# A change to a kernel

A Trainium2 kernel in Tile. Each change is traced through the code before it is run; then its result is given, and at the end why.

## The inputs

From the reference program:

~~~python
D_MODEL = 1024
BATCH = 1
SEQ = 1024
DEPTH = 1
DEC_BATCH = 1
DEC_SEQ = 64
PAST_LEN = 512
CHUNK = 64
Q_BLOCK = 128
EPS = 1e-6
MLA_HEADS = 4
Q_LORA = 384
KV_LORA = 256
QK_NOPE = 128
QK_ROPE = 64
QK_DIM = QK_NOPE + QK_ROPE
V_DIM = 128
ROPE_THETA = 10000.0
MLA_WIDTH = MLA_HEADS * V_DIM
GLA_HEADS = 4
GLA_DK = 64
GLA_DV = 128
GLA_GATE_RANK = 16
GLA_TAU = 16.0
GLA_WIDTH = GLA_HEADS * GLA_DV
MIX_WIDTH = MLA_WIDTH + GLA_WIDTH
IN_SPLITS = (Q_LORA, KV_LORA, QK_ROPE, GLA_HEADS * GLA_DK, GLA_HEADS * GLA_DK, GLA_WIDTH, GLA_GATE_RANK, GLA_WIDTH)
IN_COLS = Q_LORA + KV_LORA + QK_ROPE + 2 * GLA_HEADS * GLA_DK + GLA_WIDTH + GLA_GATE_RANK + GLA_WIDTH
D_FF = 4 * D_MODEL
kernel_name = 'hymba_mla_gla_adaln_stream_step'
_drawn_inputs = setup_inputs
def setup_inputs(seed: int = 0) -> dict:
    key = jax.random.key(seed)
    ks = jax.random.split(key, 28)
    def nrm(k, shape, s):
        return jax.random.normal(k, shape, jnp.float32) * s
    def gain(k, shape):
        return 1.0 + 0.02 * jax.random.normal(k, shape, jnp.float32)
    return {
        'x_prompt': nrm(ks[0], (BATCH, SEQ, D_MODEL), 1.0),
        'x_sample': nrm(ks[1], (DEC_BATCH, DEC_SEQ, D_MODEL), 1.0),
        'cache_mla_latent': nrm(ks[2], (DEPTH, DEC_BATCH, PAST_LEN, KV_LORA), 1.0),
        'cache_mla_krope': nrm(ks[3], (DEPTH, DEC_BATCH, PAST_LEN, QK_ROPE), 1.0),
        'state_gla': nrm(ks[4], (DEPTH, DEC_BATCH, GLA_HEADS, GLA_DK, GLA_DV), 1.0),
        'c_prompt': nrm(ks[5], (BATCH, D_MODEL), 1.0),
        'c_sample': nrm(ks[6], (DEC_BATCH, D_MODEL), 1.0),
        'w_ada': nrm(ks[7], (DEPTH, D_MODEL, 6 * D_MODEL), D_MODEL ** -0.5),
        'b_ada': nrm(ks[8], (DEPTH, 6 * D_MODEL), 0.02),
        'g_norm1': gain(ks[9], (DEPTH, D_MODEL)),
        'w_in': nrm(ks[10], (DEPTH, D_MODEL, IN_COLS), D_MODEL ** -0.5),
        'g_q_lora': gain(ks[11], (DEPTH, Q_LORA)),
        'w_uq': nrm(ks[12], (DEPTH, Q_LORA, MLA_HEADS * QK_DIM), Q_LORA ** -0.5),
        'g_kv_lora': gain(ks[13], (DEPTH, KV_LORA)),
        'w_ukv': nrm(ks[14], (DEPTH, KV_LORA, MLA_HEADS * (QK_NOPE + V_DIM)), KV_LORA ** -0.5),
        'g_q_head': gain(ks[15], (DEPTH, QK_DIM)),
        'g_k_head': gain(ks[16], (DEPTH, QK_DIM)),
        'w_gate_up': nrm(ks[17], (DEPTH, GLA_GATE_RANK, GLA_HEADS * GLA_DK), GLA_GATE_RANK ** -0.5),
        'b_gate_up': nrm(ks[18], (DEPTH, GLA_HEADS * GLA_DK), 0.1),
        'g_gla_out': gain(ks[19], (DEPTH, GLA_WIDTH)),
        'w_out': nrm(ks[20], (DEPTH, MIX_WIDTH, D_MODEL), MIX_WIDTH ** -0.5),
        'g_norm2': gain(ks[21], (DEPTH, D_MODEL)),
        'w_up': nrm(ks[22], (DEPTH, D_MODEL, D_FF), D_MODEL ** -0.5),
        'w_down': nrm(ks[23], (DEPTH, D_FF, D_MODEL), D_FF ** -0.5),
    }
def setup_inputs(seed=0):
    import zlib
    import numpy as np
    out = dict(_drawn_inputs(seed))
    spreads = {}
    factors = {'cache_mla_krope': 4.311,
     'g_norm1': 3.115,
     'g_q_lora': 24.199,
     'g_kv_lora': 7.148,
     'g_q_head': 25.071,
     'g_k_head': 23.158,
     'g_gla_out': 22.333,
     'g_norm2': 10.261}
    for name, (base, spread) in spreads.items():
        noise = np.random.default_rng([zlib.crc32(name.encode()), seed]).standard_normal(out[name].shape)
        drawn = base * np.exp(spread * noise) if base else spread * noise
        out[name] = __import__('jax').numpy.asarray(drawn.astype(out[name].dtype))
    for name, factor in factors.items():
        out[name] = (out[name] * factor).astype(out[name].dtype)
    return out
~~~

## The kernel

This version passes the check below. Parts that the changes do not touch are left out, as marked.

~~~python
from contextlib import ExitStack
import numpy as np
import concourse.bass as bass
import concourse.tile as tile
from concourse import mybir
from concourse.masks import make_identity
from concourse._compat import with_exitstack
F32 = mybir.dt.float32
F32R = mybir.dt.float32r
I32 = mybir.dt.int32
AF = mybir.ActivationFunctionType
ALU = mybir.AluOpType
# ... lines 13 to 15 left out
P = 128
D = 1024
# ... lines 18 to 26 left out
TILES = [(i * P, P) for i in range(8)] + [(SEQ, DEC)]
UNITS = [(0, 1), (2, 3), (4, 5), (6, 7), (8,)]
HT = TOK // 2
# ... lines 30 to 36 left out
def interleave(gens, rest=()):
# ... lines 38 to 41 left out
    while any(s not in rest for s in streams):
        able = [s for s in streams if s.cond is None or s.cond()]
# ... lines 44 to 57 left out
def layer(ctx: ExitStack, tc: tile.TileContext, I, O):
    nc = tc.nc
    ACT, DVE, POOL, PE, SP = nc.scalar, nc.vector, nc.gpsimd, nc.tensor, nc.sync
    const = ctx.enter_context(tc.tile_pool(reuse_waits="tile", name="const", bufs=1))
# ... lines 62 to 67 left out
    def tp_bank():
        return psT.tile([P, 512], F32, name="tp")
    def g_bank():
        return psG.tile([P, 512], F32, name="g")
    def mm3(out, ah, al, bh, bl, first, last, more=False):
        PE.matmul(out, lhsT=ah, rhs=bh, start=first, stop=False, skip_group_check=more)
        PE.matmul(out, lhsT=ah, rhs=bl, start=False, stop=False, skip_group_check=more)
        PE.matmul(out, lhsT=al, rhs=bh, start=False, stop=last, skip_group_check=more)
    def heads(ap):
        return ap.rearrange("p (h t) -> p h t", h=H)
    def split(hi, lo, src, eng):
        ACT.copy(hi, src)
        eng.tensor_tensor(out=lo, in0=src, in1=f32(hi), op=ALU.subtract)
    def sub(out, a, b, eng):
        eng.tensor_tensor(out=out, in0=a, in1=b, op=ALU.subtract)
    vs = const.tile([91, P], F32, name="vs")
    SP.dma_start(vs, I["vecs"])
    ident = const.tile([P, P], F32, name="ident")
    make_identity(nc, ident)
    mhalf = const.tile([P, 4], F32, name="mhalf")
    POOL.memset(mhalf, -0.5)
    scT = const.tile([P, KT, 32], F32, name="scT")
    POOL.memset(scT, 0.0)
    ones = const.tile([P, P], F32, name="ones")
    POOL.memset(ones, 1.0)
    def rstd(out, ss, n, w, inv, eps=EPS):
        POOL.tensor_scalar(out=out, in0=ss, scalar1=inv, scalar2=eps, op0=ALU.mult, op1=ALU.add)
        POOL.tensor_tensor(out=out, in0=out, in1=mhalf[:n, :w], op=ALU.pow)
    vT = const.tile([P, 91], F32, name="vT")
    pv = tp_bank()
    PE.transpose(pv[:, 0:91], vs, ident[:91, :91])
    DVE.tensor_copy(vT, pv[:, 0:91])
    cT, g1T, g2T, bT = vT[:, 0:16], vT[:, 16:24], vT[:, 24:32], vT[:, 32:80]
    gqlT, gkvT, gglT, gqhT, gkhT = vT[:, 80:83], vT[:, 83:85], vT[:, 85:89], vT[:, 89:90], vT[:, 90:91]
    tc.keep_in_program_order(ACT.activation(scT[:, :, 0:2], cT.rearrange("p (s k) -> p k s", s=2), AF.Silu))
    tc.keep_in_program_order(ACT.preload_act_table_set("natural_log_exp_and_others"))
    modT = const.tile([P, 6, KT, 2], F32, name="modT")
    G12 = const.tile([P, 2, KT, 2], F32, name="G12")
    kraw = const.tile([P, 13, 64], F32, name="kraw")
    mscq = const.tile([P, 9], F32, name="mscq")
    cq_d = dram.tile([P, 3, TOK], F32, name="cq_d")
    lat_d = dram.tile([P, 2, TOK], F32, name="lat_d")
    r_d = dram.tile([P, H, TOK], F32, name="r_d")
    mix_d = dram.tile([P, 8, TOK], F32, name="mix_d")
    u_d = dram.tile([7, 16, P, HT], F32, name="u_d")
    x2_d = dram.tile([P, 8, TOK], F32, name="x2_d")
    def mod_rows(m, k):
        return I["w_ada"][k * P:(k + 1) * P, m * D:(m + 1) * D]
    def mod_vec(m, wpool, tag, mpool, bank, ahead, was=None, after=3500):
        wait = 3500 if was is None else 1000
        was = dict(was or {})
        def load(k):
            was[k] = wpool.tile([P, D], F32, name=tag)
            SP.dma_start(was[k], mod_rows(m, k))
        for k in range(ahead):
            load(k)
        acc = None
        for k in range(KT):
            yield 0, wait, None
            wait = min(wait, after)
            if acc is None:
                acc = bank()
            for j in range(4):
                mm = PE.matmul(acc[32 * j:32 * j + 32, 0:256], lhsT=scT[:, k, :], rhs=was[k][:, 256 * j:256 * (j + 1)],
                               start=(k == 0), stop=(k == KT - 1), tile_position=(0, 32 * j))
                if not ahead:
                    tc.keep_in_program_order(mm)
            if k + ahead < KT and ahead:
                load(k + ahead)
            yield 500, 0, None
        ms = mpool.tile([P, 256], F32, name="lat", bufs=1)
        ACT.copy(ms, acc[:, 0:256])
        yield 0, 1000, None
        tp = tp_bank()
        for hf in range(2):
            PE.transpose(tp[:, hf * P:(hf + 1) * P], ms[:, hf * P:(hf + 1) * P], ident)
        src = tp[:, 0:256].rearrange("p (h j r) -> p j h r", h=2, r=32)[:, :, :, 0:2]
        bia = bT[:, 8 * m:8 * m + 8].rearrange("p (j h s) -> p j h s", h=2, s=1).broadcast_to([P, 4, 2, 2])
        DVE.tensor_tensor(out=modT[:, m].rearrange("p (j h) s -> p j h s", h=2), in0=src, in1=bia, op=ALU.add)
        if m in (1, 4):
            i, gT = (0, g1T) if m == 1 else (1, g2T)
            DVE.tensor_scalar(out=G12[:, i], in0=modT[:, m], scalar1=1.0, scalar2=None, op0=ALU.add)
            DVE.tensor_tensor(out=G12[:, i], in0=G12[:, i],
                              in1=gT.rearrange("p (k s) -> p k s", s=1).broadcast_to([P, KT, 2]), op=ALU.mult)
        yield 300, 0, None
    wctx = ctx.enter_context(ExitStack())
# ... lines 154 to 173 stand in the diff
            if u + 3 < len(units):
                load(u + 3)
            yield 0, 1500, None
        groups[key] = (wh, wl)
    done = set()
    def has(*keys):
        return lambda: all(k in done or k in groups for k in keys)
    hctx = ctx.enter_context(ExitStack())
    dp = hctx.enter_context(tc.tile_pool(reuse_waits="tile", name="dp", bufs=2, side="right"))
    hpool = hctx.enter_context(tc.tile_pool(reuse_waits="tile", name="hpool", bufs=1, side="right"))
    actx = ctx.enter_context(ExitStack())
    def attn_pool(name, bufs):
        return actx.enter_context(tc.tile_pool(reuse_waits="tile", name=name, bufs=bufs))
    gctx = ExitStack()
    gqkp = gctx.enter_context(tc.tile_pool(reuse_waits="tile", name="gqkp", bufs=1))
    ada = [hpool.tile([P, KT, D // 2], F32, name="ada", tag="hl"), gqkp.tile([P, KT, D // 2], F32, name="ada", tag="gqk")]
    h, gqk = {}, []
    def w_in_cols(a, b):
        return I["w_in"][:, a:b]
    GROUPS = [("A0", 704, 960), ("A1", 960, 1216), ("B1", 1480, 1744), ("B0", 1216, 1480), ("C0", 1744, 2000),
              ("C1", 2000, 2256), ("D1", 384, 704)]
# ... lines 195 to 201 stand in the diff
        wh, wl = groups[key]
        ms = slice(P * m, P * m + P)
        ps = mm_bank()
        for kt in range(KT):
            mm3(ps[:, :cn], wh[:, kt, ms], wl[:, kt, ms], h["h"][:, kt, c0:c0 + cn], h["l"][:, kt, c0:c0 + cn],
                kt == 0, kt == KT - 1)
            yield 480, 0, None
        return ps[:, :cn]
    def rows(key, off, n, w):
        wh, wl = groups[key]
        ps = mm_bank()
        for kt in range(KT):
            mm3(ps[:n, :w], h["h"][:, kt, off:off + n], h["l"][:, kt, off:off + n], wh[:, kt, :w], wl[:, kt, :w],
                kt == 0, kt == KT - 1)
            yield w * 1.25, 0, None
        return ps[:n, :w]
    with ExitStack() as sctx:
        xp = sctx.enter_context(tc.tile_pool(reuse_waits="tile", name="xp0", bufs=1))
        hf = xp.tile([P, KT, TOK], F32, name="hf")
        bcs = {}
        def load_x(c):
            c0, cn = CHUNKS[c]
            for k in (0, 4):
                SP.dma_start(hf[:, k:k + 4, c0:c0 + cn],
                             I["x_T"][k * P:(k + 4) * P, c0:c0 + cn].rearrange("(k p) n -> p k n", p=P))
        def load_mod(hf):
            for k in range(0, KT, 2):
                SP.dma_start(ada[hf][:, k:k + 2], I["w_ada"][k * P:(k + 2) * P, D + 512 * hf:D + 512 * hf + 512]
                             .rearrange("(k p) n -> p k n", p=P))
        raw0 = sctx.enter_context(tc.tile_pool(reuse_waits="tile", name="raw0", bufs=1))
        first = {}
        def load_first(hf):
            for j in range(2):
                t = (raw0 if hf == j == 0 else rawp).tile([P, 4, 256], F32, name="raw")
                for u in (2 * hf, 2 * hf + 1):
                    first[j, u] = t[:, 2 * (u - 2 * hf):2 * (u - 2 * hf) + 2]
                    _, a, b = GROUPS[j]
                    SP.dma_start(first[j, u], w_in_cols(a, b)[2 * u * P:2 * u * P + 2 * P].rearrange("(k p) n -> p k n", p=P))
        def split_first(hf, j):
            for u in (2 * hf, 2 * hf + 1):
                wh, wl = groups[GROUPS[j][0]]
                hi, lo, raw = wh[:, 2 * u:2 * u + 2], wl[:, 2 * u:2 * u + 2], first.pop((j, u))
                mm = ACT.copy(hi, raw)
                m2 = DVE.tensor_tensor(out=lo, in0=raw, in1=f32(hi), op=ALU.subtract)
                if hf == 0:
                    tc.keep_in_program_order(mm)
                    tc.keep_in_program_order(m2)
            done.add(f"half {hf} {j}")
        def first_groups():
            yield 0, 1000, has("mod 1 1")
            for j in range(2):
                split_first(1, j)
                yield 0, 700, None
        def scales(c, between=None):
            c0, cn = CHUNKS[c]
            sq = xp.tile([P, KT, 384], F32, name="sq")
            for k in (0, 4):
                mm = ACT.activation(sq[:, k:k + 4, :cn], hf[:, k:k + 4, c0:c0 + cn], AF.Square)
                if c == 0:
                    tc.keep_in_program_order(mm)
            yield 600, 1000, None
            for a, n in ((0, 2), (0, 1), (4, 2), (4, 1)) if c == 0 else ((0, 4), (0, 2), (0, 1)):
                mm = DVE.tensor_tensor(out=sq[:, a:a + n, :cn], in0=sq[:, a:a + n, :cn],
                                       in1=sq[:, a + n:a + 2 * n, :cn], op=ALU.add)
                if c == 0:
                    tc.keep_in_program_order(mm)
            yield 300, 1500 if c == 0 else 3000, None
            blocks = [(o, min(P, cn - o)) for o in range(0, cn, P)]
            pm = tp_bank()
            halves = (0, 4) if c == 0 else (0,)
            for j, (o, n) in enumerate(blocks):
                for k in halves:
                    mm = PE.matmul(pm[:n, j:j + 1], lhsT=sq[:, k, o:o + n], rhs=ones[:, 0:1], start=(k == 0),
                                   stop=(k == halves[-1]))
                    if c == 0:
                        tc.keep_in_program_order(mm)
            st = xp.tile([P, 3], F32, name="st", bufs=2)
            def pin(mm):
                if c == 0:
                    tc.keep_in_program_order(mm)
# ... lines 282 to 285 left out
            dg = xp.tile([P, 3, P], F32, name="dg")
            for j, (o, n) in enumerate(blocks):
                DVE.tensor_scalar(out=dg[:n, j, :n], in0=ident[:n, :n], scalar1=st[:n, j:j + 1], scalar2=None, op0=ALU.mult)
            yield 0, 1500 if c == 0 else 2000, None
            bcs[c] = g_bank()
            for j, (o, n) in enumerate(blocks):
                mm = PE.matmul(bcs[c][:, o:o + n], lhsT=ones[:n, :], rhs=dg[:n, j, :n], start=True, stop=True)
# ... lines 293 to 302 left out
        def normed(c):
            c0, cn = CHUNKS[c]
            bc = bcs.pop(c)
            for k in range(KT):
                yield 600, 0, has(f"mod 1 {k // 4}")
# ... lines 308 to 316 left out
        def start():
# ... lines 318 to 324 left out
            acc = g_bank()
            for j in range(2):
                groups[GROUPS[j][0]] = [wp.tile([P, 8, 256], F32R, name=n) for n in ("wh", "wl")]
# ... lines 328 to 336 left out
            yield 0, 0, has("mod 1 0")
# ... lines 338 to 349 left out
        def scale_rows(hf, acc, ks):
            for k in ks:
                for j in range(4):
                    mm = PE.matmul(acc[32 * j:32 * j + 32, 0:P], lhsT=scT[:, k, :], rhs=ada[hf][:, k, P * j:P * j + P],
# ... lines 354 to 356 left out
        def scale_end(hf, acc):
# ... lines 358 to 361 left out
            tp = tp_bank()
            mm = PE.transpose(tp[:, 0:P], ms, ident)
# ... lines 364 to 375 left out
        def scale():
            yield 0, 0, has("mod 1 0")
            acc = g_bank()
# ... lines 379 to 384 left out
        def shifts():
            yield 0, 1000, has("half 1 1", "h 1")
            load_x(2)
            yield from mod_vec(0, rawp, "raw", dp, mm_bank, 3, after=1500)
            sh = modT[:, 0]
            split(h["h"][:, :, TOK:], h["l"][:, :, TOK:], sh, DVE)
            done.add("shift")
            for c in range(3):
                c0, cn = CHUNKS[c]
                yield 2000, 0, has(f"qk {c}")
# ... lines 395 to 417 left out
        def qk():
            c0, cn = CHUNKS[0]
            banks = [(2 * g + m, g, m, mm_bank()[:, :cn]) for g in range(2) for m in range(2)]
            for hf in range(2):
                for i, g, m, ps in banks:
                    yield 0, 0, has(f"half {hf} {g}", f"h 0 {hf}")
                    wh, wl = groups[f"A{g}"]
                    ms = slice(P * m, P * m + P)
                    for kt in range(4 * hf, 4 * hf + 4):
                        mm3(ps, wh[:, kt, ms], wl[:, kt, ms], h["h"][:, kt, c0:c0 + cn], h["l"][:, kt, c0:c0 + cn],
                            kt == 0, kt == KT - 1)
                        yield 480, 0, None
                    if hf:
                        for a, b in pieces(c0, c0 + cn):
                            ACT.activation(qk_place((i + 2) % 4, a, b), ps[:, a - c0:b - c0], AF.Copy,
                                           scale=0.125 if g == 0 else 1.0)
            done.add("qk 0")
            for c, (c0, cn) in list(enumerate(CHUNKS))[1:]:
                for g in range(2):
                    yield 600, 1000, has(f"A{g}", f"h {c}", *(["shift"] if c == 2 else []))
                    scale = 0.125 if g == 0 else 1.0
                    for m in range(2):
                        ps = yield from columns(f"A{g}", m, c0, cn + (2 if c == 2 else 0))
                        r = 2 * (1 - g) + m
                        if c < 2:
                            for a, b in pieces(c0, c0 + cn):
                                ACT.activation(qk_place(r, a, b), ps[:, a - c0:b - c0], AF.Copy, scale=scale)
                            continue
                        add = xp.tile([P, 2], F32, name="add", bufs=2)
                        DVE.tensor_scalar(out=add, in0=ps[:, cn:], scalar1=scale, scalar2=None, op0=ALU.mult)
                        for s, a, b in spans(c):
                            ACT.activation(qk_place(r, a, b), ps[:, a - c0:b - c0], AF.Identity,
                                           bias=add[:, s:s + 1], scale=scale)
                        old = qk_place(r, 0, c0)
                        DVE.tensor_scalar(out=old, in0=old, scalar1=add[:, 0:1], scalar2=None, op0=ALU.add)
                    if c == 2:
                        done.add(f"end A{g}")
                done.add(f"qk {c}")
        weights = Stream(loader())
        interleave([start(), scale(), first_groups(), weights, shifts(), qk()], rest=(weights,))
    gqk = gqk[0]
    with gctx:
        big = gctx.enter_context(tc.tile_pool(reuse_waits="tile", name="big", bufs=1))
        gw = gctx.enter_context(tc.tile_pool(reuse_waits="tile", name="gw", bufs=2))
        sm = gctx.enter_context(tc.tile_pool(reuse_waits="tile", name="smg", bufs=2))
        gkv_bc = dp.tile([P, 256], F32, name="gkv_bc", bufs=1)
        past = {}
# ... lines 465 to 467 left out
        load_past(0, dp.tile([P, 256], F32, name="past", bufs=1))
# ... lines 469 to 480 left out
        indi = big.tile([P, 2], F32, name="indi")
        ACT.dma_start(indi, I["gla_ind"])
# ... lines 483 to 489 left out
        def main():
            yield 0, 0, has("B1")
            for c in range(3):
# ... lines 493 to 495 left out
                for part in (tl[:2], tl[2:]) if c < 2 else (tl,):
                    for i, off, n in part:
                        ps = yield from rows("B1", off, n, 264)
                        gvs[i] = gw.tile([P, 512], F32, name="gv", bufs=7)
                        gl = sm.tile([P, 16], F32, name="gl")
                        DVE.tensor_copy(gl[:n], ps[:, 248:264])
                        ACT.copy(gvs[i][:n, 264:512], ps[:, 0:248])
                        tp = tp_bank()
                        PE.transpose(tp[0:16, 0:n], gl[:n], ident[:n, :n])
                        DVE.tensor_copy(glr[0:16, off - c0:off - c0 + n], tp[0:16, 0:n])
                    t0, tn = part[0][1], sum(n for _, _, n in part)
                    for p in range(2):
                        z = g_bank()
                        PE.matmul(z[:, :tn], lhsT=wg[:, p * P:(p + 1) * P], rhs=glr[:, t0 - c0:t0 - c0 + tn],
# ... lines 510 to 512 left out
                        ACT.activation(a[:, :tn], a[:, :tn], AF.Exp, scale=-1.0)
# ... lines 514 to 520 left out
                for i, off, n in tl:
                    yield 0, 0, has("B0")
# ... lines 523 to 525 left out
            done.update(("end B0", "end B1"))
        def gate_cols():
            for g in range(2):
                yield 2000, 0, has(f"C{g}")
# ... lines 530 to 535 left out
                done.add(f"end C{g}")
        def latents():
            yield 2000, 0, has("D1")
            for i in (8, 0, 1, 2, 3, 4, 5, 6, 7):
# ... lines 540 to 556 left out
                while len(tails) > (0 if i == 7 else 1):
                    j, o2, n2, c2 = tails.pop(0)
                    tp = tp_bank()
                    for b in range(2):
                        PE.transpose(tp[:, b * P:b * P + n2], c2[:n2, b * P:(b + 1) * P], ident[:n2, :n2])
                    cl = dp.tile([P, 2, P], F32, name="cl", bufs=1)
                    for b in range(2):
                        ACT.activation(cl[:, b, :n2], tp[:, b * P:b * P + n2], AF.Copy, scale=gkvT[:, b:b + 1])
# ... lines 565 to 567 left out
            done.add("end D1")
        tails = []
        def gla():
            tails = []
            def begin(u):
                off, n = TILES[UNITS[u][0]]
                nt = len(UNITS[u])
                w = nt * n
# ... lines 576 to 578 left out
                def prep(hf):
# ... lines 580 to 584 left out
                    for r in range(2):
                        ACT.activation(dv[:, :, r], dv[:, :, r], AF.Exp, scale=(2 * r - 1) / 16.0)
                    kv = gqk[:, 4 * off:4 * off + 2 * (2 * w + hf)].rearrange("p (g z) -> p g z", g=2)[:, :, 0:2 * w]
                    DVE.tensor_tensor(out=dv, in0=dv, in1=kv.rearrange("p g (x s h) -> p s x g h", s=2, h=hf)[:, 0], op=ALU.mult)
                    return d
                pr = gw.tile([P, 2, 2 * P], F32, name="pr", bufs=1)
                DVE.tensor_tensor(out=pr[:, :, :w], in0=q, in1=k, op=ALU.mult)
                halves = [64 >> lv for lv in range(7) if 2 * (64 >> lv) <= n]
                ready = [prep(halves[0])]
                be = sm.tile([P, 2, 2], F32, name="be")
                DVE.tensor_scalar(out=be[:, :, :nt], in0=b.rearrange("p c (a t) -> p c a t", t=n)[:, :, :, n - 1],
                                  scalar1=1.0 / 16, scalar2=None, op0=ALU.mult)
                E1 = gw.tile([P, 2, 2 * P], F32, name="E1")
                ACT.activation(E1[:, :, :w], b, AF.Exp, scale=1.0 / 16)
                kk = gw.tile([P, 2, 2 * P], F32, name="kk", bufs=1)
                for p in range(2):
                    for a in range(nt):
                        ACT.activation(kk[:, p, n * a:n * a + n], b[:, p, n * a:n * a + n], AF.Exp, bias=be[:, p, a:a + 1],
                                       scale=-1.0 / 16)
                return q, k, prep, pr, halves, ready, E1, kk
            def state(i, n, a, E1, kt_, sb_old, sb_new):
                gv = gvs[i]
                sp = g_bank()
                for p in range(2):
                    PE.matmul(sp[:, 256 * p:256 * p + 256], lhsT=kt_[:n, P * p:P * p + P],
                              rhs=gv[:n, 256 * p:256 * p + 256], start=True, stop=True)
                for p in range(2):
                    for j in range(2):
                        ps, cs = slice(64 * j, 64 * j + 64), slice(P * j, P * j + P)
                        src = sp[ps, 256 * p + P * j:256 * p + P * j + P]
                        if i == 0:
                            ACT.copy(sb_new[ps, p, cs], src)
                        else:
                            DVE.scalar_tensor_tensor(out=sb_new[ps, p, cs], in0=sb_old[ps, p, cs],
                                                     scalar=E1[ps, p, n * a + n - 1:n * a + n], in1=src,
                                                     op0=ALU.mult, op1=ALU.add)
                if i >= 7:
                    dst = O["st_s"] if i == 8 else O["st_p"]
                    for p in range(2):
                        for j in range(2):
                            SP.dma_start(dst[2 * p + j], sb_new[64 * j:64 * j + 64, p, P * j:P * j + P])
            def out(i, n, a, qe, ST, sb_old):
                gv = gvs[i]
                o = mm_bank()
                for p in range(2):
                    if i != 0:
                        PE.matmul(o[:n, 256 * p:256 * p + 256], lhsT=qe[:, p, n * a:n * a + n], rhs=sb_old[:, p, :],
                                  start=True, stop=False)
                    for j in range(2):
                        hd = 2 * p + j
                        PE.matmul(o[:n, P * hd:P * hd + P], lhsT=ST[:n, a, hd, :n], rhs=gv[:n, P * hd:P * hd + P],
                                  start=(i == 0), stop=(i == 0 or j == 1))
                og = gw.tile([P, 512], F32, name="og", bufs=2)
                s4 = sm.tile([P, 8], F32, name="s4")
                for hd in range(H):
                    ACT.activation(og[:n, P * hd:P * hd + P], o[:n, P * hd:P * hd + P], AF.Square,
                                   accum_out=s4[:n, hd:hd + 1])
                rstd(s4[:n, 4:8], s4[:n, 0:4], n, 4, 1.0 / P)
                DVE.tensor_tensor(out=heads(og)[:n], in0=heads(o)[:n],
                                  in1=s4[:n, 4:8].rearrange("p (h t) -> p h t", t=1).broadcast_to([n, H, P]), op=ALU.mult)
                tails.append((TILES[i][0], n, og))
            def tail():
                off, n, og = tails.pop(0)
                tp = tp_bank()
                for hd in range(H):
                    PE.transpose(tp[:, P * hd:P * hd + n], og[:n, P * hd:P * hd + P], ident[:n, :n])
                mo = gw.tile([P, H, P], F32, name="mog", bufs=1)
                for hd in range(H):
                    ACT.activation(mo[:, hd, :n], tp[:, P * hd:P * hd + n], AF.Copy, scale=gglT[:, hd:hd + 1])
                SP.dma_start(mix_d[:, 4:8, off:off + n], mo[:, :, :n])
            def can(u):
                return has(*(f"gates {i}" for i in UNITS[u]))
            begun = None
            for u, tl in enumerate(UNITS):
                n, nt = TILES[tl[0]][1], len(tl)
                w = n * nt
                if begun is None:
                    yield 0, 500, can(u)
                    begun = begin(u)
                    yield 0, 2500, None
# ... lines 665 to 678 stand in the diff
                if len(ready) == 1:
                    ready.append(prep(halves[1]))
                kts = []
                yield 300, 1000, None
                for lv, hf in enumerate(halves):
                    d, nb = ready.pop(0), n // (2 * hf)
                    if lv + 2 < len(halves):
                        ready.append(prep(halves[lv + 2]))
                    elif begun is None:
                        if u + 1 < len(UNITS) and can(u + 1)():
                            begun = begin(u + 1)
                    else:
                        begun[5].append(begun[2](begun[4][1]))
                    sc = [(mm_bank if lv % 2 else g_bank)()[:, 0:2 * nt * (n // 2)].rearrange("p (a c t) -> p a c t", a=nt, c=2)
                          for j in range(2)]
                    dv = d.rearrange("p (c a x r h) -> p c a x r h", c=2, a=nt, r=2, h=hf)
                    for a in range(nt):
                        for p in range(2):
                            for j in range(2):
                                rs = slice(64 * j, 64 * j + 64)
                                PE.matmul(sc[j][:n, a, p].rearrange("p (b h) -> p b h", h=hf),
                                          lhsT=d[rs, w * p + n * a:w * p + n * a + n],
                                          rhs=dv[rs, p, a, :, 1], start=True, stop=True)
                    for j in range(2):
                        src = sc[j][:n].rearrange("p a c (b h) -> p (a c) b h", h=hf)
                        to = ST[:n, 0:nt].rearrange("p a (c j) t -> p j (a c) t", j=2)[:, j][:, :, :n] \
                            .rearrange("p g (b r h) -> p r g b h", r=2, h=hf)[:, 1]
                        if nb == 1:
                            ACT.copy(to[:hf], src[:hf])
                        else:
                            mlv = 6 - (hf.bit_length() - 1)
                            DVE.copy_predicated(to, masks[:n, mlv, :n // 2].rearrange("p (o b h) -> p o b h", o=1, h=hf)
                                                .broadcast_to([n, 2 * nt, nb, hf]), src)
                    yield 600, 2200, None
                    if lv < nt:
                        tp = tp_bank()
                        for p in range(2):
                            PE.transpose(tp[:n, P * p:P * p + P], kk[:, p, n * lv:n * lv + n], ident)
                        kts.append(gw.tile([P, 256], F32, name="kt_", bufs=2))
                        ACT.copy(kts[lv][:n], tp[:n, 0:256])
                    if lv == 2:
                        i = tl[0]
                        yield 0, 0, has(f"v {i}")
                        olds = (SBk[2], SBk[1]) if i == 8 else (SBk[i % 2], SBk[(i + 1) % 2])
                        state(i, n, 0, E1, kts[0], *olds)
                    if lv >= 3 and tails:
                        tail()
                for a, i in enumerate(tl):
                    yield 0, 0, has(f"v {i}")
                    out(i, n, a, qe, ST, olds[a])
                    yield 850, 300, None
                if nt == 2:
                    state(tl[1], n, 1, E1, kts[1], olds[1], olds[0])
                done.update(f"gla {i}" for i in tl)
            yield 0, 3000, None
            while tails:
                tail()
            done.add("gla out")
        def gates():
            yield 0, 2000, has("end C1", "gla out")
            for i, (off, n) in enumerate(TILES):
                r, mx = (gw.tile([P, 512], F32, name="gv", bufs=7) for _ in range(2))
                SP.dma_start(heads(r)[:, :, :n], r_d[:, :, off:off + n])
                SP.dma_start(heads(mx)[:, :, :n], mix_d[:, 4:8, off:off + n])
                yield 0, 1000, None
                r, mx = (heads(t)[:, :, :n] for t in (r, mx))
                ACT.activation(r, r, AF.Silu)
                (DVE if i % 2 else DVE).tensor_tensor(out=r, in0=r, in1=mx, op=ALU.mult)
                SP.dma_start(mix_d[:, 4:8, off:off + n], r)
        lats = Stream(latents())
        interleave([weights, gla(), main(), gate_cols(), gates(), lats], rest=(weights, lats))
    awb = attn_pool("awb", 1)
    kvA = attn_pool("kvA", 1)
    kw = attn_pool("kw", 2)
    SP.dma_start(kraw[:, 8:12], I["cache_mla_krope"].rearrange("(t p) d -> p t d", p=P))
    tabk = awb.tile([P, 8, 2, 64], F32, name="tabk")
    grow = awb.tile([P, 2, 64], F32, name="grow")
    epsq = awb.tile([P, 9], F32, name="epsq")
    SP.dma_start(grow[:, 0], I["g_q_head"][:, P:192].broadcast_to([P, 64]))
    ACT.dma_start(grow[:, 1], I["g_k_head"][:, P:192].broadcast_to([P, 64]))
# ... lines 759 to 761 left out
        DVE.tensor_tensor(out=t, in0=t, in1=grow[:, w:w + 1].broadcast_to([P, 16, 64]), op=ALU.mult)
# ... lines 763 to 770 left out
    def get_T(pool, src, nb, off, n, tag):
        raw = pool.tile([P, nb, P], F32, name=tag, bufs=2)
        SP.dma_start(raw[:, :, :n], src[:, :, off:off + n])
# ... lines 774 to 778 left out
        DVE.tensor_tensor(out=cl[:, :, :n], in0=raw[:, :, :n], in1=f32(ch[:, :, :n]), op=ALU.subtract)
        return ch, cl
    def keys_values(lh, ll, ki, tab, n, kv, slot):
# ... lines 782 to 788 left out
        DVE.tensor_tensor(out=a[:n, 0], in0=kraw[:n, ki], in1=tabk[:n, tab, 0], op=ALU.mult)
        DVE.tensor_tensor(out=t_[:n, 0], in0=kraw[:n, ki], in1=tabk[:n, tab, 1], op=ALU.mult)
        DVE.tensor_tensor(out=R[:n, 0, :, 0:32], in0=a[:n, :, 0:32].broadcast_to([n, 2, 32]),
                          in1=t_[:n, :, 32:64].broadcast_to([n, 2, 32]), op=ALU.subtract)
        DVE.tensor_tensor(out=R[:n, 0, :, 32:64], in0=a[:n, :, 32:64].broadcast_to([n, 2, 32]),
                          in1=t_[:n, :, 0:32].broadcast_to([n, 2, 32]), op=ALU.add)
        kr = kw.tile([P, H, P], F32, name="krt", bufs=1)
        for g in range(2):
            pk = g_bank()
# ... lines 798 to 809 left out
        DVE.tensor_tensor(out=kn[:n], in0=kn[:n], in1=rs, op=ALU.mult)
        DVE.tensor_tensor(out=kr[:n], in0=R[:n].rearrange("p t d c -> p t (d c)").broadcast_to([n, H, P]),
                           in1=rs, op=ALU.mult)
        cs = slice(P * slot, P * slot + n)
        yield 0, 4500, None
        tp = heads(tp_bank())
        for hd in range(H):
            PE.transpose(tp[:, hd, :n], kn[:n, hd], ident[:n, :n])
        ACT.activation(kv.kh[:, :, cs], tp[:, :, :n], AF.Copy, scale=gkhT)
        DVE.scalar_tensor_tensor(out=kv.kl[:, :, cs], in0=tp[:, :, :n], scalar=gkhT, in1=f32(kv.kh[:, :, cs]),
                                 op0=ALU.mult, op1=ALU.subtract)
        yield 450, 800, None
        tp = heads(tp_bank())
        for hd in range(H):
            PE.transpose(tp[:, hd, :n], kr[:n, hd], ident[:n, :n])
        ACT.copy(kv.kr[:, :, cs], tp[:, :, :n])
        DVE.tensor_tensor(out=kv.kr[64:P, :, cs], in0=tp[64:P, :, :n], in1=f32(kv.kr[64:P, :, cs]), op=ALU.subtract)
        yield 450, 600, None
    qts = {}
    def queries(i, ch, cl_, n, tab):
# ... lines 830 to 833 left out
        for g in range(2):
            pq = g_bank()
# ... lines 836 to 848 left out
        DVE.tensor_tensor(out=a[:n], in0=qn[:n, :, P:192], in1=cs, op=ALU.mult)
        DVE.tensor_tensor(out=t_[:n], in0=qn[:n, :, P:192], in1=sn, op=ALU.mult)
        def half(t, o):
            return t[:n, :, o:o + 32].rearrange("p h (o c) -> p h o c", o=1).broadcast_to([n, H, 2, 32])
        DVE.tensor_tensor(out=qr[:n, :, :, 0:32], in0=half(a, 0), in1=half(t_, 32), op=ALU.subtract)
        DVE.tensor_tensor(out=qr[:n, :, :, 32:64], in0=half(a, 32), in1=half(t_, 0), op=ALU.add)
# ... lines 855 to 862 left out
        tp = heads(tp_bank())
        for hd in range(H):
            PE.transpose(tp[:, hd, :n], qn[:n, hd, 0:P], ident[:n, :n])
        ACT.activation(qh[:, :, :n], tp[:, :, :n], AF.Copy, scale=gqhT)
        DVE.scalar_tensor_tensor(out=ql[:, :, :n], in0=tp[:, :, :n], scalar=gqhT, in1=f32(qh[:, :, :n]),
                                 op0=ALU.mult, op1=ALU.subtract)
        yield 0, 800, None
        tp = heads(tp_bank())
        for hd in range(H):
            PE.transpose(tp[:, hd, :n], qr[:n, hd].rearrange("p d c -> p (d c)"), ident[:n, :n])
        ACT.copy(qrh[:, :, :n], tp[:, :, :n])
        DVE.tensor_tensor(out=qrl[:, :, :n], in0=tp[:, :, :n], in1=f32(qrh[:, :, :n]), op=ALU.subtract)
# ... lines 875 to 877 left out
    def attend(i, hd, n, off, kvs, nkeys, masked):
# ... lines 879 to 882 left out
        for c in range(nch):
# ... lines 884 to 887 left out
            for j, (x, y) in enumerate(((qh, kv.kh), (qh, kv.kl), (ql, kv.kh), (qrh, kv.kr), (qrl, kv.kr))):
                PE.matmul(sp[:n, :w], lhsT=x[:, hd, :n], rhs=y[:, hd, :w], start=(j == 0), stop=(j == 4))
# ... lines 890 to 895 left out
        DVE.scalar_tensor_tensor(out=st[:n, 2:3], in0=st[:n, 0:1], scalar=-1.0, in1=rq[:n, 4 + hd:5 + hd],
                                 op0=ALU.mult, op1=ALU.mult)
        pr = [aw.tile([P, 512], F32, name="prob", bufs=4) for c in range(nch)]
        for c, (sp, w) in enumerate(banks):
            ACT.activation(pr[c][:n, :w], sp[:n, :w], AF.Exp, bias=st[:n, 2:3], scale=rq[:n, 4 + hd:5 + hd],
# ... lines 901 to 906 left out
        op = g_bank()
        nkt = (nkeys + P - 1) // P
        prev = None
        def pv(args):
            pt, k0, kn_ = args
            for k in range(kn_):
                kt = k0 + k
                kw = min(P, nkeys - P * kt)
                PE.matmul(op[:n, 0:P], lhsT=pt[:kw, k, :n], rhs=kvs[kt // 4].v[:kw, kt % 4, hd],
                          start=(kt == 0), stop=(kt == nkt - 1))
        for k0 in range(0, nkt, 4):
            kn_ = min(4, nkt - k0)
            tp = heads(tp_bank())
            pt = aw.tile([P, 4, P], F32, name="pt", bufs=3)
            full = 0
            for k in range(kn_):
                kw = min(P, nkeys - P * (k0 + k))
                PE.transpose(tp[:kw, k, :n], pr[k0 // 4][:n, P * k:P * k + kw], ident[:n, :n])
# ... lines 925 to 930 left out
            if prev is not None:
# ... lines 932 to 938 left out
        ACT.activation(mos[i][:n, hd], op[:n, 0:P], AF.Copy, scale=st[:n, 6:7])
# ... lines 940 to 946 left out
    def past_keys():
# ... lines 948 to 951 left out
        for t in range(4):
            lt = past[t]
            yield 600, 0, has("UK")
            tp = tp_bank()
            for b in range(2):
                PE.transpose(tp[:, b * P:(b + 1) * P], lt[:, b * P:(b + 1) * P], ident)
# ... lines 958 to 960 left out
                load_past(3, dp.tile([P, 256], F32, name="past", bufs=1))
# ... lines 962 to 967 left out
    def new_keys(i):
        off, n = TILES[i]
        yield 0, 0, has(f"lat {i}")
# ... lines 971 to 987 left out
    def queries_stream():
        for w, i in enumerate(ORDER):
            off, n = TILES[i]
            yield 0, 0, has("UQ")
# ... lines 992 to 996 left out
            for hd in range(H):
                units.append((i, hd))
        qctx.close()
        done.add("proj end")
    def worker():
        while True:
            yield 0, 0, lambda: units or "proj end" in done
            if not units:
                return
            i, hd = units.pop(0)
# ... lines 1007 to 1010 left out
            if i == 8:
                yield from attend(i, hd, n, off, [kvS[0], kvN[0]], PAST + DEC, False)
            else:
                yield from attend(i, hd, n, off, kvs, off + P, True)
            state["done"][i] = state["done"].get(i, 0) + 1
            if state["done"][i] == H:
                yield 0, 700, None
                tp = heads(tp_bank())
                for hd in range(H):
                    PE.transpose(tp[:, hd, :n], mos[i][:n, hd], ident[:n, :n])
# ... lines 1021 to 1031 left out
            raws[m] = rawp.tile([P, KT, P], F32, name="raw")
# ... lines 1033 to 1050 left out
    def wo_early():
        yield 0, 0, has("proj end", "mods")
        yield from wo_loader(range(5), lambda: [wp.tile([P, 20, P], F32R, name=n) for n in ("wh", "wl")])
    HW = HT // 2
    mixh, early = [], []
    def mix_pair():
        return [mixh[0].tile([P, 8, HW], F32R, name=f"m{x}0") for x in "hl"]
    def out_early():
        yield 1000, 0, has("wo 4")
        mixh.append(wctx.enter_context(tc.tile_pool(reuse_waits="tile", name="mixh", bufs=1, side="right")))
# ... lines 1061 to 1065 left out
            t = rawp.tile([P, kn, HW], F32, name="raw")
# ... lines 1067 to 1072 left out
        for m in range(4):
# ... lines 1074 to 1080 left out
            early.append(po)
    def mods():
        for m in (2, 4, 3, 5):
            yield 500, 0, lambda: state["banks"] < 4 and has("UQ")()
# ... lines 1085 to 1088 left out
    def query_latents():
        for g in range(3):
            yield from load_group(f"Q{g}", w_in_cols(P * g, P * g + P), 8, P, step=4, pool=qp,
                                  after=None if g < 2 else has("end Q0"))
    def query_main():
        pend = None
        def sums(g, c, cn, sq):
            pm = g_bank()
            for j in range((cn + P - 1) // P):
                n = min(P, cn - P * j)
                PE.matmul(pm[:n, j:j + 1], lhsT=sq[:, P * j:P * j + n], rhs=ones[:, 0:1], start=True, stop=True)
# ... lines 1100 to 1105 left out
        for g in range(3):
            yield 2000, 0, has(f"Q{g}")
            for c in (2, 0, 1):
                c0, cn = CHUNKS[c]
                ps = yield from columns(f"Q{g}", 0, c0, cn)
                if pend is not None:
# ... lines 1112 to 1119 left out
            done.add(f"end Q{g}")
        sums(*pend)
    with tc.tile_pool(reuse_waits="tile", name="qp", bufs=2) as qp:
# ... lines 1123 to 1126 left out
    DVE.tensor_scalar(out=epsq[:, 0:8], in0=mscq[:, 0:8], scalar1=EPS / 384.0, scalar2=EPS * EPS, op0=ALU.mult, op1=ALU.add)
    DVE.tensor_scalar(out=epsq[:DEC, 8:9], in0=mscq[:DEC, 8:9], scalar1=EPS / 384.0, scalar2=EPS * EPS,
                      op0=ALU.mult, op1=ALU.add)
# ... lines 1130 to 1151 left out
        DVE.tensor_tensor(out=X[21][:, :, hs], in0=X[21][:, :, hs], in1=X[22][:, :, hs], op=ALU.add)
        sub(X[12][:, :, hs], X[12][:, :, hs], X[22][:, :, hs], DVE)
        DVE.tensor_tensor(out=X[12][:, :, hs], in0=X[12][:, :, hs], in1=X[11][:, :, hs], op=ALU.add)
    with ExitStack() as octx:
        ow = octx.enter_context(tc.tile_pool(reuse_waits="tile", name="ow", bufs=1))
        nw = octx.enter_context(tc.tile_pool(reuse_waits="tile", name="nw", bufs=2))
        xw = octx.enter_context(tc.tile_pool(reuse_waits="tile", name="xw", bufs=2))
        WORDER = (0, 2, 1, 3)
# ... lines 1160 to 1164 left out
        def main():
# ... lines 1166 to 1179 left out
            for w, c in enumerate(WORDER):
# ... lines 1181 to 1192 left out
                for m in range(8):
                    yield 600, 0, has(f"wo {m}")
                    if w == 0 and m < len(early):
                        po = early[m]
                    else:
                        po = (g_bank if w == 0 and m < 6 else mm_bank)()[:, 0:HW]
# ... lines 1199 to 1215 left out
        def norm2():
            for c in WORDER:
                h, hs, parts = place(c)
                end = c == WORDER[-1]
                yield 0, 0, has("up" if end else f"x2 {c}")
# ... lines 1221 to 1223 left out
                pm = tp_bank()
                for j, (o, n) in enumerate(blocks):
                    PE.matmul(pm[:n, j:j + 1], lhsT=acc[:, o:o + n], rhs=ones[:, 0:1], start=True, stop=True)
                st = last[:, 272:275] if end else nw.tile([P, 3], F32, name="st")
# ... lines 1228 to 1230 left out
                dg = last[:, 288:672].rearrange("p (j t) -> p j t", j=3) if end else nw.tile([P, 3, P], F32, name="dg", bufs=1)
                for j, (o, n) in enumerate(blocks):
                    DVE.tensor_scalar(out=dg[:n, j, :n], in0=ident[:n, :n], scalar1=st[:n, j:j + 1], scalar2=None, op0=ALU.mult)
                yield 0, 3000, None
                bc = tp_bank()
                for j, (o, n) in enumerate(blocks):
                    PE.matmul(bc[:, o:o + n], lhsT=ones[:n, :], rhs=dg[:n, j, :n], start=True, stop=True)
# ... lines 1238 to 1250 left out
                elif not end:
# ... lines 1252 to 1258 left out
    def bank():
        rr[0] += 1
        return (mm_bank, mm_bank, mm_bank, mm_bank, tp_bank, tp_bank, g_bank, g_bank)[rr[0] % 8]()
    with ExitStack() as uctx:
        def pool(name, bufs):
            return uctx.enter_context(tc.tile_pool(reuse_waits="tile", name=name, bufs=bufs))
        def operand(ap_, arr, j):
            arr[j] = ap_.tile([P, 4, HT], F32R, name=f"{'ah' if arr is AH else 'al'}{j}")
# ... lines 1267 to 1276 left out
        slots = [(ap_.tile([P, 4, P], F32R, name=f"wh{n}"), ap_.tile([P, 4, P], F32R, name=f"wl{n}")) for n in (6, 7)]
# ... lines 1278 to 1286 left out
        def tokens():
# ... lines 1288 to 1303 left out
            yield 0, 500, has("third 1", "norm2")
# ... lines 1305 to 1319 left out
        slots = [(wq.tile([P, 4, P], F32R, name=f"wh{n}"), wq.tile([P, 4, P], F32R, name=f"wl{n}")) for n in range(6)] + slots
        turn, held = [], {}
        def weights():
            raws = {}
            def put(j, i, src, eng):
                n = (turn[-1] + 1) % len(slots) if turn else 0
                turn.append(n)
                if n in held:
                    yield 0, 0, has(held[n])
                held[n] = f"p {j} {i}"
                split(*slots[n], src, eng)
# ... lines 1331 to 1363 left out
            yield 0, 600, has("tokens 2 0")
            a, b = rest(0), rest(1)
            for j, r in ((0, a), (1, b)):
                step = next(r)
                while f"third {j}" not in done:
                    yield step
                    step = next(r)
            yield 0, 0, has("tokens 6 1")
            yield from a
            yield from b
            for j in range(2, 16):
                yield 0, 0, has(f"u {j - 2}")
# ... lines 1376 to 1384 left out
        def up():
            def product(j, i, h):
                yield 300, 0, lambda: i in warr.get(j, ()) and (i < 2 or f"tokens {i} {h}" in done)
                wh, wl = warr[j][i]
# ... lines 1389 to 1391 left out
                elif i == 5:
                    side[j, h] = g_bank()[:, 0:HT // 2]
                b = ((g_bank if j < 2 else tp_bank)()[:, 0:HT // 2] if i == 1 else side[j, h] if i > 4 else
                     chain[j, h])
                for k in range(4):
                    mm3(b, wh[:, k], wl[:, k], AH[i][:, k, hs], AL[i][:, k, hs], k == 0 and i in (0, 1, 5), k == 3,
# ... lines 1398 to 1402 left out
                def relu2(n, place, on_act):
# ... lines 1404 to 1409 left out
                    if place is not None:
# ... lines 1411 to 1464 left out
        def split_set(i, j, o, w):
            wh, wl, uh, ul = o[:, 0:512], o[:, 512:D], o[:, D:D + HT], o[:, D + HT:]
            split(wh, wl, w, DVE)
            split(uh, ul, ru.pop((i, j)), DVE)
            sets[i, j] = wh, wl, uh, ul
        def ahead():
            yield 0, 0, has("p 15 0")
# ... lines 1472 to 1475 left out
            yield 0, 3000, has("p 15 1")
# ... lines 1477 to 1482 left out
    with ExitStack() as dctx:
        PRODUCTS = (0, 2, 3, 6, 1, 5, 4)
        STEPS = [(i, j) for i in PRODUCTS for j in range(16)]
        def pool(name, bufs=1):
            return dctx.enter_context(tc.tile_pool(reuse_waits="tile", name=name, bufs=bufs))
# ... lines 1488 to 1503 left out
        ADDS = {0: ("11", False), 2: ("12", False), 3: ("22", False), 6: ("21", True), 1: ("22", True), 5: ("12", True),
# ... lines 1505 to 1507 left out
        def loads():
# ... lines 1509 to 1514 left out
            for (i, j), what in (((0, 1), (11, 2)), ((0, 4), (11, 3)), ((0, 5), (12, 0)), ((0, 6), (22, 0)), ((0, 7), "11"),
# ... lines 1516 to 1519 left out
                yield 0, 0, has(f"dn {i} {j}")
# ... lines 1521 to 1529 left out
        def operands():
            n_u = 4
            part = {}
            for n, (i, j) in enumerate(STEPS):
# ... lines 1534 to 1538 left out
                if n >= 4:
                    yield 0, 600, has("dn %d %d" % STEPS[n - 4])
# ... lines 1541 to 1578 left out
        def part(banks, i, j, m, h):
            if (m, h) not in banks:
                banks[m, h] = bank()[:, 0:HW]
            wh, wl, uh, ul = sets[i, j]
            ms, hs = slice(m * P, m * P + P), HALVES[h]
            first = i in (0, 1, 4)
            mm3(banks[m, h], wh[:, ms], wl[:, ms], uh[:, hs], ul[:, hs], first and j == 0, j == 15, not first)
        def out(i, m, h, b):
            c, end = ADDS[i]
# ... lines 1588 to 1597 left out
            elif h and end:
# ... lines 1599 to 1629 left out
    arrays, I, O = {}, {}, {}
# ... lines 1631 to 1642 left out
        I[name] = nc.dram_tensor("in_" + name, a.shape, mybir.dt.from_np(a.dtype), kind="ExternalInput").ap()
# ... lines 1644 to 1653 left out
~~~

## The check

Each version is built for the chip and then run in the instruction-level simulator with its race detector on. The run must end, and the outputs must be finite and agree with the reference within bounds. A version can fail by a data race, a semaphore race, a deadlock, NaN or inf, wrong values, a read of memory that it has not written, or a refusal by the build. The simulator fills memory that was never written with NaN and refuses most reads of bytes that still belong to an earlier tile. Tile gives a tile its slot at its first write; tiles of one tag take their slots in the order in which the code first writes them, while other ready work may be reordered; a deadlock over slots is found when the kernel is built. The race detector takes semaphore waits and drains, with what follows from them, as order. Queue order serves between TensorE's matmuls and transposes, except in the row-tile case below; on another engine it does not order a compute instruction's write after an earlier compute instruction's read, whatever the distance. It also counts as data races, when nothing orders them, two engines on one PSUM bank and 32-partition quadrant, reads included; two matmuls from different row tiles of one tiling mode into one bank and quadrant; and two Pool instructions in which different Q7 cores both read or both write the same 16 partitions, the cores being counted from each operand's start partition. A wait on an engine's compute instruction covers its earlier compute instructions. Most reads of SBUF or PSUM bytes last written under another tensor's name are refused, padding included.

## Change 1, to the kernel above

~~~diff
--- before.py
+++ after.py
@@ -154,20 +154,22 @@
     wp = wctx.enter_context(tc.tile_pool(reuse_waits="tile", name="wp", bufs=2, side="right"))
     rawp = wctx.enter_context(tc.tile_pool(reuse_waits="tile", name="rawp", bufs=3, side="right"))
     groups = {}
-    def load_group(key, src, nk, n, step=2, after=None, pool=None):
-        if after is not None:
-            yield 300, 0, after
-        wh = (pool or wp).tile([P, nk, n], F32R, name="wh")
-        wl = (pool or wp).tile([P, nk, n], F32R, name="wl")
+    def load_group(key, src, nk, n, step=2, after=None, pool=None, early=None):
         units = [(k, min(step, nk - k)) for k in range(0, nk, step)]
         raws = {}
         def load(u):
             k, kn = units[u]
             raws[u] = rawp.tile([P, kn, n], F32, name="raw")
             SP.dma_start(raws[u], src[k * P:(k + kn) * P].rearrange("(k p) n -> p k n", p=P))
+        if early is not None:
+            yield 300, 0, early
         for u in range(min(3, len(units))):
             load(u)
         yield 0, 4000, None
+        if after is not None:
+            yield 0, 0, after
+        wh = (pool or wp).tile([P, nk, n], F32R, name="wh")
+        wl = (pool or wp).tile([P, nk, n], F32R, name="wl")
         for u, (k, kn) in enumerate(units):
             ACT.copy(wh[:, k:k + kn], raws[u])
             sub(wl[:, k:k + kn], raws[u], f32(wh[:, k:k + kn]), DVE)
@@ -195,7 +197,8 @@
     def loader():
         for j, (key, a, b) in enumerate(GROUPS):
             if j >= 2:
-                yield from load_group(key, w_in_cols(a, b), 8, b - a, after=has("end " + GROUPS[j - 2][0]))
+                yield from load_group(key, w_in_cols(a, b), 8, b - a, after=has("end " + GROUPS[j - 2][0]),
+                                      early=has("shift") if j == 2 else None)
         yield from load_group("UK", I["w_ukv"], 2, 1024, step=1, after=has("end C1"))
         yield from load_group("UQ", I["w_uq"], 3, 768, step=1, after=has("end D1"))
     def columns(key, m, c0, cn):
@@ -665,14 +668,16 @@
                 q, k, prep, pr, halves, ready, E1, kk = begun
                 begun = None
                 ST = gw.tile([P, 2, H, P], F32, name="ST")
+                dq = tp_bank()
                 for a in range(nt):
-                    dq = g_bank()
                     for p in range(2):
-                        PE.matmul(dq[:n, 2 * p:2 * p + 2], lhsT=pr[:, p, n * a:n * a + n], rhs=indi, start=True, stop=True)
-                    dg = sm.tile([P, 4], F32, name="dg")
-                    DVE.tensor_copy(dg[:n], dq[:n, 0:4])
+                        PE.matmul(dq[:n, 4 * a + 2 * p:4 * a + 2 * p + 2], lhsT=pr[:, p, n * a:n * a + n], rhs=indi,
+                                  start=True, stop=True)
+                dg = sm.tile([P, 8], F32, name="dg")
+                DVE.tensor_copy(dg[:n, 0:4 * nt], dq[:n, 0:4 * nt])
+                for a in range(nt):
                     for hd in range(H):
-                        ACT.activation(ST[:n, a, hd, :n], ident[:n, :n], AF.Copy, scale=dg[:n, hd:hd + 1])
+                        ACT.activation(ST[:n, a, hd, :n], ident[:n, :n], AF.Copy, scale=dg[:n, 4 * a + hd:4 * a + hd + 1])
                 DVE.tensor_tensor(out=kk[:, :, :w], in0=kk[:, :, :w], in1=k, op=ALU.mult)
                 qe = gw.tile([P, 2, 2 * P], F32, name="qe", bufs=1)
                 DVE.tensor_tensor(out=qe[:, :, :w], in0=q, in1=E1[:, :, :w], op=ALU.mult)
~~~

### Trace

1. The diff in order.
 - `load_group`: the `raw` tiles of `rawp` (three slots) are allocated and loaded before the `after` condition instead of after it. The `wh`/`wl` tiles are still created after it, now behind the loads. A new `early` gate stands before the loads.
 - `loader`: B1 (j = 2) gets `early=has("shift")`. Every other group gets no early gate.
 - `gla`: `dq` moves from `g_bank()` inside the loop to one `tp_bank()` for both tiles. `dg` grows from 4 to 8 columns under the same `sm` tag, with one copy for both tiles. The ACT scale index becomes `4 * a + hd`.

2. Are `wh` and `wl` still the right tiles? Creation comes after `yield 0, 0, after`, and the first writes are `ACT.copy(wh[:, k:k + kn], raws[u])` and `sub(wl...)`, as before. Slots go at first write, so moving the `tile()` call changes no byte. `groups[key] = (wh, wl)` still follows the last unit. B1's slot is that of A0, and `end A0` is set after A0's last columns are emitted; the order A0, A1, B1, B0, C0, C1, D1, UK, UQ alternates two slots, each taken after the previous owner's end key. This closes.

3. Raw slots for B1. The units are (0,2), (2,2), (4,2), (6,2), so three are loaded at once and the fourth from inside the loop. Could these fill `rawp` while `shifts` runs `mod_vec(0, rawp, "raw", dp, mm_bank, 3, after=1500)`? If B1 held all three raws while waiting for `end A0`, the mod loads would need a slot whose release needs A0's end, which itself needs `shift`: a cycle. The gate `early=has("shift")` is met only by `done.add("shift")`, after `mod_vec` has emitted all its reads. `shifts` itself starts after `half 1 1`, so the first-group raws are split as well. That line closes it.

4. Middle trip: B0 (j = 3). After B1's four units are split, B0's raws 0, 1 and 2 are loaded with no gate, reusing slots whose readers are already emitted. They are held until `end A1`. The A1 columns read `h` and A1's weights and need no `rawp` tile. C0, C1 and D1 likewise wait for `end B1`, `end B0` and `end C0`; `main` and `gate_cols` show no `rawp` tile in their printed lines. Held raws block nobody there.

5. Last trips. UK has two units of [128, 1, 1024], and UQ three of [128, 1, 768]. UQ's three fill `rawp` and are held until `end D1`, set at the end of `latents`. `lats` is in `rest` and may run on into the later interleave. Who else takes `raw` then? `query_latents` calls `load_group` for Q0 with no `after`, and its raws come from `rawp`. `mods` waits for `has("UQ")`, and `wo_early` for `proj end` and `mods`, so those come later.

6. Could Q0 close a cycle? Q0's loads would wait for UQ's copies, which wait for D1's release of its `wh` slot, which needs the remaining D1 rows. If Q0's columns are emitted before those rows, and both draw from `mm_bank`, the D1 rows' bank comes after the Q0 bank in tag order, and the chain is circular. This requires several latent tiles left after the second interleave. That interleave ends only after `gates`, which waits for `end C1` and `gla out` and then spends nine yields of 1000, room in which `lats` can advance. Q0 also spends 4000 before its copies and 2000 more in `query_main`. The list of streams at the query interleave is left out, as is most of the body of `latents`. The printed lines neither establish nor exclude the cycle, so it stays an open risk.

7. The `dq` bank, unit 0: n = 128, nt = 2. The four matmuls write columns 0:2, 2:4, 4:6 and 6:8, each with `start=True, stop=True`. The Trainium skill's PSUM page says that `first_mm` clears bits and not data, and nothing here accumulates later, so columns 0:2 survive the later starts. The copy reads `dq[:n, 0:8]`, all written. Last unit: n = 64, nt = 1, columns 0:4 written and read on 64 partitions. Every read is covered.

8. Operands of the new copy. VectorE reads PSUM fp32 and writes SBUF. The ACT scale `dg[:n, 4 * a + hd:4 * a + hd + 1]` is a [n, 1] pointer; for a = 1, hd = 3 it is column 7, inside 8. For a = 1 the old bank's columns 0:4 became 4:8, so the indices agree. `dg` grows 16 bytes a partition, which is small.

9. Two engines on the `dq` bank: PE writes, then DVE reads the columns written. Tile orders same-tile accesses, and the next `tp` owner waits for the copy. Could `tp` order close a ring? `dq` needs `pr` and `indi`, both emitted earlier, and `pr` (one slot) was last read by the previous unit's emitted `dq`. No yield separates `tp_bank()` from its reader. It closes, with fewer `g` banks used.

10. SP traffic: raw loads now come earlier in emission. They read external weights and write only released slots, so no DRAM write-read pair arises.

11. Weighing. The arithmetic and bank changes hold. The riskiest new access is a raw tile held over a wait: closed for B1 by `early=has("shift")`, and for Q0 only if `lats` is nearly done when the query interleave starts. A slot deadlock at build is the one fault in view, but it rests on lines left out. The forecast leans to a pass, with deadlock the alternative.

Verdict before the run: it passes the check (chance of passing: 62 in 100).

### Result

The version passed the check. It also gave the right result on a Trainium2 chip.

## Why change 1 passed

A near version deadlocked:

~~~text
DeadlockException: Deadlock detected!
Tile wh_779 (needed by I-781, InstTensorCopy from kernel.py::174) is waiting for a slot of tag 'wh' (without tag= or offset=, a tile's tag is its name) of pool 'wp' (bufs=2); all of that tag's slots are held by wh_157, wh_159.
Tile raw_459 (needed by I-460, InstDMACopy from kernel.py::121) is waiting for a slot of tag 'raw' (without tag= or offset=, a tile's tag is its name) of pool 'rawp' (bufs=3); all of that tag's slots are held by raw_144, raw_146, raw_148.
[cut]
~~~

From that version to this one:

~~~diff
--- before.py
+++ after.py
@@ -198,5 +198,6 @@
         for j, (key, a, b) in enumerate(GROUPS):
             if j >= 2:
-                yield from load_group(key, w_in_cols(a, b), 8, b - a, after=has("end " + GROUPS[j - 2][0]))
+                yield from load_group(key, w_in_cols(a, b), 8, b - a, after=has("end " + GROUPS[j - 2][0]),
+                                      early=has("shift") if j == 2 else None)
         yield from load_group("UK", I["w_ukv"], 2, 1024, step=1, after=has("end C1"))
         yield from load_group("UQ", I["w_uq"], 3, 768, step=1, after=has("end D1"))
~~~

The place most likely to break is the three `raw` slots of `rawp`. With the loads now ahead of `after`, B1's loader can fill all three slots and then hold them until `end A0`, because their first reader is `ACT.copy(wh[:, k:k + kn], raws[u])`, which writes a `wh` slot that A0 must first give up.

`end A0` is added only for chunk 2 in `qk`, which waits for `"shift"`, and `shift` follows `mod_vec(0, rawp, "raw", ...)`, which itself loads `raw` tiles.

The near version, without the gate, shows that ring. `wh_779` waits while `wh_157` and `wh_159` hold both slots of `wp`. `raw_459`, needed by a DMA copy, waits while `raw_144`, `raw_146` and `raw_148` hold all three `raw` slots. Counted in the printed code, line 121 is the DMA of `load` in `mod_vec`, and line 174 is the `ACT.copy` in `load_group`. The message gives no line for the three `raw` holders; B1's loads are the ones that fit.

The differing line, `early=has("shift") if j == 2 else None`, makes B1 emit its loads only after `done.add("shift")`, when `mod_vec` has written all its tiles. The rule, from the code and the message: a slot held across a wait must not be needed by the work that ends the wait.

Later groups have no gate, but the printed work that ends their waits takes no `raw` tile.

The trace in hindsight. The forecast was right. Step 3 decided it: it named the ring through `end A0` and `shift` and the gate that breaks it. Step 6 rested on left-out lines, the body of `latents` and the stream list of the later interleave; the pass settles that no slot cycle through Q0 arises in this build. Step 4 also leaned on only the printed lines of `main` and `gate_cols`, and the build bears it out.

To carry over. When loads are moved ahead of a wait, list every other user of the same pool tag that must run before that wait can end, and check that the early loads cannot take all its slots first, by a gate as here or otherwise.
